# A change to a kernel

A Trainium2 kernel in raw Bass. Each change is traced through the code before it is run; then its result is given, and at the end why.

## The inputs

From the reference program:

~~~python
D_MODEL = 1024
BATCH = 1
SEQ = 512
DEPTH = 1
DEC_BATCH = 8
DEC_SEQ = 1
PAST_LEN = 4096
PAGE_SIZE = 128
MIX_WIDTH = D_MODEL
GM_WIDTH = MIX_WIDTH // 2
CV_WIDTH = MIX_WIDTH - GM_WIDTH
GM_HEADS = 4
GM_HEAD_DIM = GM_WIDTH // GM_HEADS
CHUNK = 128
CV_GROUPS = 4
CONV_WIDTH = 31
IN_COLS = 2 * GM_WIDTH + 2 * CV_WIDTH
N_MEM = 256
XA_HEADS = 4
XA_HEAD_DIM = D_MODEL // XA_HEADS
N_GROUPS = 4
EXPERTS_PER_GROUP = 8
TOP_K_IN_GROUP = 2
EXPERT_FF = D_MODEL // 4
EPS = 1e-6
kernel_name = "hymba_gmlp_conformer_memxattn_hmoe_step"
~~~

The reference program's inputs, by name, type and shape:

~~~text
x_prompt: float32 [1, 512, 1024]
x_sample: float32 [8, 1, 1024]
mem_prompt: float32 [1, 256, 1024]
cache_conv: float32 [1, 8, 30, 512]
cache_mem_k: float32 [1, 8, 256, 4, 256]
cache_mem_v: float32 [1, 8, 256, 4, 256]
norm_mix_g: float32 [1, 1024]
w_in: float32 [1, 1024, 2048]
gm_ln_g: float32 [1, 4, 128]
gm_ln_b: float32 [1, 4, 128]
gm_ws: float32 [1, 4, 128, 128]
gm_bs: float32 [1, 4, 128]
conv_w: float32 [1, 31, 512]
conv_b: float32 [1, 512]
cv_ln_g: float32 [1, 512]
cv_ln_b: float32 [1, 512]
w_out: float32 [1, 1024, 1024]
norm_mem_g: float32 [1, 1024]
norm_xa_g: float32 [1, 1024]
xa_wq: float32 [1, 1024, 1024]
xa_wk: float32 [1, 1024, 1024]
xa_wv: float32 [1, 1024, 1024]
xa_wo: float32 [1, 1024, 1024]
norm_ffn_g: float32 [1, 1024]
router_g: float32 [1, 1024, 4]
router_g_b: float32 [1, 4]
router_e: float32 [1, 1024, 4, 8]
router_e_b: float32 [1, 4, 8]
exp_w1: float32 [1, 4, 8, 1024, 256]
exp_w3: float32 [1, 4, 8, 1024, 256]
exp_w2: float32 [1, 4, 8, 256, 1024]
final_norm_g: float32 [1024]
~~~

## The kernel

This version passes the check below. Parts that the changes do not touch are left out, as marked.

~~~python
from contextlib import ExitStack
import numpy as np
import concourse.bass as bass
from concourse import mybir
F32 = mybir.dt.float32
F32R = mybir.dt.float32r
I32 = mybir.dt.int32
ALU = mybir.AluOpType
ACT = mybir.ActivationFunctionType
AX_X = mybir.AxisListType.X
P = 128
D = 1024
KT_D = D // P
SEQ = 512
NS = 8
T = SEQ + NS
HT = T // 2
R = NS * 4
TILES = [(0, P), (P, P), (2 * P, P), (3 * P, P), (SEQ, NS)]
NT = len(TILES)
GM = 512
HEADS = 4
TAPS = 31
# ... lines 24 to 30 left out
FF = 256
EPS = 1e-6
CHUNK = 2048
SLOT_BYTES = 4 * CHUNK
RAW = 4
BAND = 32
CAP = P // 2
# ... lines 38 to 49 stand in the diff
LIST = BAND
assert COLS <= LIST
RING = 7
ROWS = 4
ROUTE_BY_PE = {"first_pos": 1, "count": 2, "rank": 3, "block": 4, "starts": 5, "place": 6, "ids": 7, "of_slot": 8}
ROUTE_BY_DVE = {"first_hot": 2, "less": 3, "at_place": 4, "at_rank": 5, "over": 6}
TURNS = MORE_ITEMS // 4
EXPERT_BYTES = 3 * SLOT_BYTES
# ... lines 58 to 66 left out
SPREAD = 8
TURNED = [SPREAD - 1 if (q + n // 2) % 2 else 0 for q, r in enumerate(ALL_ROUNDS) for n in range(len(r))]
WHOLE = [p for p in range(EXPERTS) if CAPS[p] == P]
MASK = [TURNED[p] + (P // 2 if p in WHOLE[1::2] else 0) for p in range(EXPERTS)]
# ... lines 71 to 77 stand in the diff
    out, at = [], 0
    while at < len(values):
        n, step = 1, values[at + 1] - values[at] if at + 1 < len(values) else 0
# ... lines 81 to 89 left out
LOGIT_HALVES = [(0, 2 * P), (2 * P, T - 2 * P)]
LOGIT_BAND = P // 2
W_IN_COLS = [1024, 1536, 1280, 1792, 512, 768, 0, 256]
STREAM = ([("x", 0), ("x", 1)] + [("w_in", i) for i in range(8)] + [("mem", 0)]
# ... lines 94 to 101 left out
HOME = [HOMES.get(key, c % RAW) for c, key in enumerate(STREAM)]
BEFORE = [next((b for b in range(c - 1, -1, -1) if HOME[b] == HOME[c]), None) for c in range(len(STREAM))]
AT = {key: c for c, key in enumerate(STREAM)}
WEIGHTS = [key for key in STREAM if key[0][0] == "w"]
# ... lines 106 to 129 left out
    kind, i = WEIGHTS[n]
    if kind in ("wk", "wv"):
        return MM_AT[(kind, i // 2)] + 1
    return MM_AT[("wo", 2 * i + 1, 1) if kind == "wo" else (kind, 2 * i + 1)] + 1
def trunk_kernel(nc, a, outs):
    (y_prompt, y_sample, conv_prompt, conv_sample, gmv_prompt, gmv_sample, mem_k_out, mem_v_out) = outs
# ... lines 136 to 138 left out
    with ExitStack() as ctx:
        def sem(name):
            return ctx.enter_context(nc.semaphore(name))
        base = (nc.sbuf_base + 63) // 64 * 64
# ... lines 143 to 148 left out
        def at(name, shape, dt, offset):
            return nc.alloc_sbuf_tensor_at(name, shape, dt, offset=offset)
        def sb(name, shape, dt=F32):
            return at(name, shape, dt, room(4 * int(np.prod(shape[1:]))))
# ... lines 153 to 202 left out
        ids = sb("ids", [P, COLS], I32)
        gids = sb("gids", [P, COLS], I32)
        of_slot = sb("of_slot", [P, 2, COLS])
        now = sb("now", [P, 2, 2])
        g_idx = sb("g_idx", [P, 2], I32)
        s_idx = sb("s_idx", [P, 2], I32)
# ... lines 209 to 212 left out
        free_at = sb("free_at", [P, TURNS, 2], I32)
        tok_ss = sb("tok_ss", [P, NT])
        diag = at("diag", [P, NT, P], F32, z_at)
        band = sb("band", [P, BAND])
        two_rows = sb("two_rows", [P, NS, NS])
# ... lines 218 to 223 stand in the diff
        cHf = at("cHf", [P, 8, T], F32, ch_at)
        cLf = at("cLf", [P, 8, T], F32, cl_at)
        dw = [at(f"dw{i}", [P, 2, PE_TAPS, BAND], F32, o) for i, o in enumerate((extra_at, v_at))]
        conv_sq = at("conv_sq", [P, 4, T], F32, ch_at + 4 * ROW)
        xs_rows = at("xs_rows", [NS, D], F32, cl_at)
# ... lines 229 to 249 left out
        x2 = at("x2", [P, NT, D], F32, xh_at)
        fin_g = at("fin_g", [P, D], F32, xh_at + 4 * NT * D)
# ... lines 252 to 313 left out
        zone = [raw_at[0] + EXPERT_BYTES * i for i in range(5)]
# ... lines 315 to 319 left out
        w13 = [at(f"w13_{i}", [P, 2, KT_D, FF], F32, o) for i, o in enumerate(w13_at)]
        w2s = [at(f"w2_{i}", [P, 2, D], F32, o) for i, o in enumerate(w2_at)]
        row_hot = at("row_hot", [P, 2, NT, P], F32R, zone[3] + 2 * SLOT_BYTES)
        hot_col = at("hot_col", [P, 2, NT, LIST], F32, s_at)
        hot_no = at("hot_no", [P, 2, NT, LIST], F32R, s_at + 1280)
        hot_two = at("hot_two", [P, 2, NT, 2, LIST], F32, s_at + 2560)
        first_hot = at("first_hot", [P, NT, 2, CAP], F32R, s_at + 2560)
# ... lines 327 to 332 stand in the diff
        yr = [at(f"yr{i}", [P, 2, D], F32, zone[0] + SLOT_BYTES * i) for i in range(NT)]
        yo = [at(f"yo{i}", [P, D], F32, zone[4] + 4096 * i) for i in range(NT - 1)]
        sq_junk = at("sq_junk", [P, D], F32, zone[4] + 4096 * NT)
        PART = D // NS
        N_PARTS = NS * NS
        yr_s, yo_s, fin_gs, sq_junk_s = (at(name, [P, PART], F32, zone[4] + 4096 * (NT - 1) + 512 * i)
                                         for i, name in enumerate(("yr_s", "yo_s", "fin_gs", "sq_junk_s")))
        ps = [ctx.enter_context(nc.psum_tensor(f"ps{i}", [P, 2, 512], F32)) for i in range(4)]
        mm = ps[0:2]
        tv = [ps[2][:, b, :] for b in range(2)]
        ta = [ps[3][:, b, :] for b in range(2)]
# ... lines 344 to 399 left out
        route_made = sem("route_made")
# ... lines 401 to 422 left out
        rs_made = sem("rs_made")
        xe_zero = sem("xe_zero")
# ... lines 425 to 432 stand in the diff
        xv_ready = sem("xv_ready")
        hid_ready = sem("hid_ready")
        gate_ready = sem("gate_ready")
# ... lines 436 to 439 left out
        y_done = sem("y_done")
        y_half = sem("y_half")
        y_ready = sem("y_ready")
        y_stored = [sem(f"y_stored{i}") for i in range(ROWS)]
        pool_waits = sem("pool_waits")
        sp_waits = sem("sp_waits")
        yr_in = [sem(f"yr_in{i}") for i in range(NT)]
        rows_back = sem("rows_back")
        y_sum = sem("y_sum")
        y_total = sem("y_total")
        y_sq = sem("y_sq")
        y_ms = sem("y_ms")
        y_root = sem("y_root")
        y_out = sem("y_out")
        y_saved = sem("y_saved")
        fg_in = sem("fg_in")
# ... lines 456 to 461 left out
        def block_read(eng, n):
            kind, i = WEIGHTS[n]
            if kind in ("wk", "wv") and i % 2 == 0:
                eng.wait_ge(kv_half, (2 if kind == "wv" else 0) + i // 2 + 1)
            else:
                eng.wait_ge(mm_ready, mm_after(n))
        def raw_in(eng, key):
            c = AT[key]
            loads = sum(int(STREAM[i][0] != "x" and STREAM[i] != ("w_in", 0)) for i in range(c + 1) if HOME[i] == HOME[c])
            eng.wait_ge(landed[HOME[c]], 16 * loads)
            return raw[HOME[c]]
        def x_row(eng, j):
# ... lines 474 to 476 left out
            eng.wait_ge(x_landed[j], 16)
            return raw[HOME[AT[("x", j // 2)]]][:, (j % 2) * D:(j % 2 + 1) * D]
# ... lines 479 to 486 stand in the diff
        block = ctx.enter_context(nc.Block())
        @block.sync
        def _(sp):
            def load(c):
                kind, i = STREAM[c]
# ... lines 492 to 565 left out
            def wait(s, value):
                sp.wait_ge(s, value)
                sp.sem_inc(sp_waits, 1)
            def load_half(s, e, h):
                dst = w13[s][:].rearrange("p w k f -> p w (k f)")
                src = (w1, w3)[h]
                sp.dma_start(dst[:, h:h + 1, :], src[bass.ds(e, 1)].rearrange("o p f -> p o f")).then_inc(w13_in[h][s], 16)
# ... lines 573 to 575 left out
            def load_down(s, e):
                sp.dma_start(w2s[s][:].rearrange("p k d -> p (k d)").rearrange("p (o f) -> p o f", o=1),
                             w2[bass.ds(e, 1)].rearrange("o p f -> p o f")).then_inc(w2_in[s], 16)
# ... lines 579 to 599 left out
            load_down(4, 4)
            sp.wait_ge(xe_landed[0], 16)
            load_gate_up(5, 5)
# ... lines 603 to 610 stand in the diff
                        sp.wait_ge(free, q + 1)
                        for p, e in zip(coming, which):
                            load_half(p % RING, e, h)
                        if q == 0 and h == 0:
                            sp.wait_ge(route_by_pe, ROUTE_BY_PE["of_slot"])
                            load_down(5, 5)
                    sp.wait_ge(y_done, q + 1)
                    for p, e in zip(coming, which):
                        load_down(p % RING, e)
            sp.wait_ge(route_made, 4)
            sp.wait_ge(pass_ready, 1)
            loops_n = sp.value_load(more[0:1, 0:1], min_val=1, max_val=TURNS)
            with sp.Fori(0, loops_n) as it:
                for r in range(2):
                    which = [expert_at(it * 4 + (FIXED + 2 * r + n)) for n in range(2)]
                    rounds = sp.value_load(free_at[0:1, bass.ds(it, 1), r:r + 1].rearrange("p t o -> p (t o)"),
                                           min_val=1, max_val=PAIRS + 2 * TURNS)
# ... lines 628 to 654 stand in the diff
            sp.wait_ge(y_saved, 16 * (NT + 1))
            sp.wait_ge(out_stored, 16)
# ... lines 657 to 661 left out
        def _(act):
            act.dma_start(cols[:], a["columns"]).then_inc(params_in, 16)
# ... lines 664 to 675 left out
            def square(k, n0):
                if n0 + k >= 2:
                    act.wait_ge(sq_added, n0 + k - 1)
                act.activation(zt[k % 2][:], xT[:, k, :], ACT.Square).then_inc(sq_ready, 1)
# ... lines 680 to 859 left out
            act.dma_start(gk[:], a["norm_ffn_g"][0].rearrange("(p k) -> p k", k=KT_D)).then_inc(r_in, 16)
            act.dma_start(r_bias[:, 0:NG], a["router_g_b"][0:1, :].broadcast_to([P, NG])).then_inc(r_in, 16)
# ... lines 862 to 874 left out
            act.activation(rs5[:], rs5[:], ACT.Sqrt).then_inc(rs_root, 1)
            for j, (t0, n) in enumerate(TILES):
# ... lines 877 to 879 left out
                for b in range(2):
                    src = take(f"t{j}{b}")
                    act.activation(x2[0:n, j, 512 * b:512 * b + 512], src[0:n, :], ACT.Copy).then_inc(ta_used, 1)
                act.wait_ge(ta_used, TA_AT[f"t{j}1"] + 1)
# ... lines 884 to 893 stand in the diff
            def silu_of(q, j, rs, old=True):
                act.wait_ge(gate_ready, q + 1)
                if old:
# ... lines 897 to 930 stand in the diff
        def _(dve):
            own_n = [0]
            def link(ins):
                own_n[0] += 1
                ins.then_inc(own, 1)
                dve.wait_ge(own, own_n[0])
# ... lines 937 to 1407 left out
            for i in range(2):
                slot_b = slot_f[:, 0, i, :].rearrange("p (t o) -> p t o", o=1).broadcast_to([P, NT, P])
                dve.tensor_tensor(row_hot[:, i], row_n.broadcast_to([P, NT, P]), slot_b, ALU.is_equal).then_inc(hot_ready, 1)
# ... lines 1411 to 1422 left out
            dve.tensor_copy(order[0:1, 0:EXPERTS], mm[0][0:1, 1, EXPERTS:2 * EXPERTS]).then_inc(order_ready, 1)
            dve.wait_ge(route_by_pe, ROUTE_BY_PE["ids"])
            listed = mm[1][:, 0, P:P + COLS]
            link(dve.tensor_scalar(empty[:], listed, 0.0, float(NOBODY), ALU.is_equal, ALU.mult))
# ... lines 1427 to 1438 stand in the diff
            items = count_to[0:1, 0:OVER].rearrange("p (m o) -> p m o", o=1).broadcast_to([1, OVER, EXPERTS])
            ends_b = through[0:1].rearrange("p (o e) -> p o e", o=1).broadcast_to([1, OVER, EXPERTS])
# ... lines 1441 to 1443 left out
            total = through[0:1, EXPERTS - 1:EXPERTS]
# ... lines 1445 to 1448 left out
            def gate_of(q, j, rs, old=True):
                dve.wait_ge(silu_ready, q + 1)
                dve.wait_ge(hid_ready, q + 1)
                if old:
                    dve.wait_ge(at_done, q)
                dve.scalar_tensor_tensor(gated[:], ta[1][:, 0:FF], rs, silu[:], ALU.mult, ALU.mult).then_inc(gated_ready, 1)
            def act_columns_out(q, old=True):
                dve.wait_ge(at_done, q + 1)
                if old:
                    dve.wait_ge(y_done, q)
                dve.tensor_copy(aT[:], ta[0][:, 0:2 * P].rearrange("p (k t) -> p k t", k=2)).then_inc(at_ready, 1)
            def rows_out(q, i, weight):
                for b in range(2):
# ... lines 1462 to 1508 stand in the diff
            def open_tv(name):
                assert TV_ORDER[tv_n[0]] == name, (name, TV_ORDER[tv_n[0]])
# ... lines 1511 to 1592 left out
            for m in range(2, 16):
# ... lines 1594 to 1600 left out
                if m >= 12:
                    if m == 12:
                        pe.wait_ge(z_act, 8)
                    for j in ((0, 1), (2, 3), (4,), ())[m - 12]:
                        t0, n = TILES[j]
# ... lines 1606 to 1609 left out
            def mem_turned(i):
                slot = raw_in(pe, ("mem", 0))
                out = open_tv(f"mem{i}")
                for kk in range(2):
                    for t in range(2):
                        c = t * D + (2 * i + kk) * P
# ... lines 1616 to 1622 stand in the diff
                    for c in range(4):
                        last = pe.matmul(out[r // 2][c * BAND:(c + 1) * BAND, r % 2, :], dw[c // 2][rows, c % 2, k - V_TAPS, :],
                                         glu[rows, c, k:k + SEQ], start=k == V_TAPS, stop=k == TAPS - 1)
# ... lines 1626 to 1629 left out
                pe.wait_ge(glu_ready, 4)
                pe.wait_ge(dw_ready, 4)
# ... lines 1632 to 1638 stand in the diff
                for r in range(4):
                    rows = slice(r * BAND, (r + 1) * BAND)
                    for c in range(4):
# ... lines 1642 to 1648 stand in the diff
                pe.wait_ge(convs_done, 4)
                o = open_tv("cs")
# ... lines 1651 to 1884 left out
            pe.matmul(mm[1][:, 1, EXPERTS:2 * EXPERTS], over_b, through_of[:], start=True, stop=True).then_inc(route_by_pe, 1)
# ... lines 1886 to 1899 left out
            def slot_lists():
                pe.wait_ge(rs_hot_ready, 2)
                listed(ta[0], lambda n, i, j: hot_two[0:n, i, j].rearrange("p w c -> p (w c)"), lambda x: x.bitcast(F32))
            def gathered_columns(i, gathers):
                pe.wait_ge(xe_landed[i], 16 * gathers)
                rows = xe[i][:].rearrange("s (p k) -> s k p", k=KT_D)
# ... lines 1906 to 1914 stand in the diff
                for h, ready in enumerate((gate_ready, hid_ready)):
                    for s, count in loads:
                        pe.wait_ge(w13_in[h][s], count * 16)
# ... lines 1918 to 1924 stand in the diff
                        between()
            def act_columns(q, old=True):
                pe.wait_ge(gated_ready, q + 1)
                if old:
                    pe.wait_ge(at_ready, q)
                rows = gated[:].rearrange("s (p k) -> s k p", k=2)
                for k in range(2):
                    last = turn(ta[0][:, k * P:(k + 1) * P], rows[:, k, :])
                last.then_inc(at_done, 1)
            def down(q, loads, old=True):
                pe.wait_ge(at_ready, q + 1)
                if old:
                    pe.wait_ge(y_ready, q * 2)
                for s, count in loads:
                    pe.wait_ge(w2_in[s], count * 16)
                cap = P // len(loads)
                for b in range(2):
                    c = slice(512 * b, 512 * b + 512)
                    for k in range(2):
                        for n, (s, _) in enumerate(loads):
                            half = slice(n * cap, (n + 1) * cap)
                            last = pe.matmul(mm[1][half, b, :], aT[:, k, half], w2s[s][:, k, c], start=k == 0, stop=k == 1)
                    last.then_inc((y_half, y_done)[b], 1)
            def slots_of(q):
                return [(p % RING, p // RING + 1) for p in ROUNDS[q]]
            kept_busy(ta[1][:, 0:P], 6)
# ... lines 1951 to 1979 stand in the diff
        def _(pool):
            def wait(s, value):
                pool.wait_ge(s, value)
                pool.sem_inc(pool_waits, 1)
            pool.memset(ident[:], 0.0).then_inc(pool_made, 1)
            pool.wait_ge(pool_made, 1)
            pool.affine_select(out=ident[:], in_=ident[:], compare_op=ALU.not_equal, fill=1.0, base=0,
                               pattern=[[-1, P]], channel_multiplier=1).then_inc(pool_made, 1)
            pool.memset(upper[:], 1.0).then_inc(pool_made, 1)
            pool.wait_ge(pool_made, 3)
            pool.affine_select(out=upper[:], in_=upper[:], compare_op=ALU.is_gt, fill=0.0, base=0,
                               pattern=[[1, P]], channel_multiplier=-1).then_inc(pool_made, 1)
            pool.memset(two_rows[:], 0.0).then_inc(pool_made, 1)
            pool.memset(same_token[:], 1.0).then_inc(pool_made, 1)
            pool.wait_ge(pool_made, 6)
            for i in range(2):
                pool.wait_ge(pool_made, 6 + 2 * i)
                pool.affine_select(out=two_rows[:], in_=two_rows[:], compare_op=ALU.not_equal, fill=1.0, base=-NS * i,
                                   pattern=[[-2 * NS, NS], [-1, NS]], channel_multiplier=1).then_inc(pool_made, 1)
                pool.affine_select(out=same_token[:], in_=same_token[:], compare_op=ALU.is_ge, fill=0.0, base=(NS - 1) * i,
                                   pattern=[[NS * (2 * i - 1), NS], [0, NS]], channel_multiplier=1 - 2 * i).then_inc(pool_made, 1)
            pool.wait_ge(consts_in, 16 * 6)
            pool.affine_select(out=wsT[:], in_=wsT[:], compare_op=ALU.is_ge, fill=0.0, base=0,
                               pattern=[[0, HEADS], [1, P]], channel_multiplier=-1).then_inc(masked, 1)
# ... lines 2004 to 2013 left out
            for h in range(HEADS):
# ... lines 2015 to 2019 left out
                pool.dma_start(qb[h % 2][:], q_rows[h:h + 1].broadcast_to([P, NS, XH_DIM])).then_inc(qb_in[h % 2], 16)
# ... lines 2021 to 2025 left out
            pool.iota(prio[:], pattern=[[-1, 8]], base=8, channel_multiplier=0,
                      allow_small_or_imprecise_dtypes=True).then_inc(route_made, 1)
            for row, values in ((rank_row, [BY_RANK.index(p) for p in range(EXPERTS)]),
                                (first_row, [FIRST[p] + CAPS[p] - OVER_FIRST + (MASK[p] << MASK_AT) for p in BY_RANK]),
                                (cap_row, [CAPS[p] for p in BY_RANK]), (place_cap, CAPS)):
# ... lines 2031 to 2037 stand in the diff
                pool.memset(key_row[:, e:e + 1], -float((e + 1) * STATIC_KEY))
            pool.iota(key_row[:, STATIC:], pattern=[[-1, EXPERTS - STATIC]], base=EXPERTS - STATIC - 1, channel_multiplier=0,
                      allow_small_or_imprecise_dtypes=True)
            pool.iota(token_no[:], pattern=[[P, NT]], base=-NO_TOKEN, channel_multiplier=1,
                      allow_small_or_imprecise_dtypes=True)
            pool.iota(part_no[:], pattern=[[0, 1]], base=0, channel_multiplier=1,
                      allow_small_or_imprecise_dtypes=True).then_inc(route_made, 1)
            pool.iota(ident_no[:], pattern=[[1, 2], [2 * P, NT]], base=1, channel_multiplier=2,
                      allow_small_or_imprecise_dtypes=True).then_inc(route_made, 1)
            for b in range(P // BAND):
                pool.iota(row_to[:, b * BAND:(b + 1) * BAND].rearrange("p (g r) -> p g r", g=SPREAD),
                          pattern=[[1, SPREAD], [SPREAD, BAND // SPREAD]], base=b * BAND, channel_multiplier=0,
                          allow_small_or_imprecise_dtypes=True)
            pool.iota(count_to[:], pattern=[[1, LIST]], base=0, channel_multiplier=0,
                      allow_small_or_imprecise_dtypes=True).then_inc(route_made, 1)
            add_squares(1, 7)
            pool.wait_ge(tv_ready, TV_AT["r2"] + 1)
            pool.memset(xe[0][:], 0.0).then_inc(xe_zero, 1)
            pool.memset(xe[1][:], 0.0).then_inc(xe_zero, 1)
            def gather(i, index):
                pool.indirect_dma_start(out=xe[i][:], out_offset=None, in_=x_rows,
                                        in_offset=bass.IndirectOffsetOnAxis(ap=index, axis=0),
                                        bounds_check=T - 1, oob_is_err=False).then_inc(xe_landed[i], 16)
            def scatter(i, index):
                pool.indirect_dma_start(out=y_rows, out_offset=bass.IndirectOffsetOnAxis(ap=index, axis=0),
                                        in_=xe[i][:], in_offset=None, bounds_check=2 * T - 1,
                                        oob_is_err=False).then_inc(y_stored[i], 16)
# ... lines 2065 to 2068 left out
            gather(0, first_gids[:])
            pool.wait_ge(gids_ready, 2)
            gather(1, gids[:, 1:2])
            pool.wait_ge(pass_ready, 1)
# ... lines 2073 to 2105 stand in the diff
        ("conv_sample", (1, NS, PAST, GM)), ("gmv_prompt", (1, 1, P, GM)), ("gmv_sample", (1, NS, 1, GM)),
        ("mem_k_prompt", (1, 1, MEM, HEADS, XH_DIM)), ("mem_v_prompt", (1, 1, MEM, HEADS, XH_DIM))]
def laid_out(inputs):
# ... lines 2109 to 2111 left out
        if kind in ("wk", "wv"):
# ... lines 2113 to 2139 left out
        "final_g_parts": np.tile(inputs["final_norm_g"].reshape(NS, D // NS), (NS, 1)),
# ... lines 2141 to 2156 left out
~~~

## The check

Each version is built for the chip and then run in the instruction-level simulator with its race detector on. The run must end, and the outputs must be finite and agree with the reference within bounds. A version can fail by a data race, a semaphore race, a deadlock, NaN or inf, wrong values, a read of memory that it has not written, or a refusal by the build. The simulator fills memory that was never written with NaN and refuses most reads of bytes that still belong to an earlier tile.

## Change 1, to the kernel above

~~~diff
--- before.py
+++ after.py
@@ -38,12 +38,15 @@
 SINGLES = 4
 STATIC = 7
 ROUNDS = []
-for kind in "PPPPSPPPSQSPQS":
+for kind in "PPPPSPPPSQSQSP":
     p = ROUNDS[-1][-1] + 1 if ROUNDS else 0
     ROUNDS.append(tuple(range(p, p + {"S": 1, "P": 2, "Q": 4}[kind])))
 PAIRS = len(ROUNDS)
 FIXED = 28
-assert ROUNDS[-1][-1] + 1 == FIXED and PAIRS % 2 == 0
+assert ROUNDS[-1][-1] + 1 == FIXED
+LATE = PAIRS - 1
+LATE_PLACES = ROUNDS[LATE]
+LOOP_J = (LATE % 2, (LATE + 1) % 2)
 OVER = 2 * T // CAP
 MORE_ITEMS = EXPERTS - FIXED + OVER
 COLS = PAIRS + MORE_ITEMS // 2 + 2
@@ -71,7 +74,11 @@
 MASK_AT = 13
 assert max(MASK) < P and P * 2 ** 6 == 1 << MASK_AT
 ROUND_OF = {p: q for q, r in enumerate(ROUNDS) for p in r}
-FREE_AT = [max(ROUND_OF[FIXED + 2 * r + n - RING] for n in range(2)) + 1 for r in range(2)]
+BEFORE_LOOP = LATE_PLACES[0]
+LOOP_SLOTS = [(BEFORE_LOOP + n) % RING for n in range(4)]
+LATE_SLOTS = [(BEFORE_LOOP + 4 + n) % RING for n in range(2)]
+assert len(LATE_PLACES) == 2
+FREE_AT = [max(ROUND_OF[BEFORE_LOOP + 2 * r + n - RING] for n in range(2)) + 1 for r in range(3)]
 OVER_BLOCK = 2 * len(ALL_ROUNDS)
 STEP_LIMIT = 1 << 15
 def runs_of(values):
@@ -218,6 +225,7 @@
         same_token = sb("same_token", [NS * NS, NS, NS])
         cs = sb("cs", [P, 4, NS])
         fin_ss = sb("fin_ss", [P, NT])
+        late_no = sb("late_no", [P, 1])
         first_gids = sb("first_gids", [P, 1], I32)
         first_no = sb("first_no", [P, NT, 2], F32R)
         token_no = sb("token_no", [P, NT])
@@ -327,6 +335,11 @@
         run_sum = at("run_sum", [P, NT - 1, EXPERTS], F32, ch_at + 6912)
         xe = [at(f"xe{i}", [P, D], F32, o) for i, o in enumerate((rstd_at, z_at, glu_at, glu_at + 4096))]
         xeT = [at(f"xeT{i}", [P, KT_D, P], F32, ch_at + 4096 * i) for i in range(2)]
+        xeT.append(at("xeT2", [P, KT_D, P], F32, zone[4]))
+        token_row = at("token_row", [P, T], F32, zone[4] + 2 * 4096)
+        hot_late = at("hot_late", [P, SEQ], F32, zone[4] + 3 * 4096)
+        hot_s = at("hot_s", [P, NS, NS * NS], F32, zone[4] + 4 * 4096 + 2048)
+        hot_s_own = at("hot_s_own", [P, NS, NS * NS + 1], F32, zone[4] + 4 * 4096 + 2048)
         silu = at("silu", [P, FF], F32, s_at)
         gated = at("gated", [P, FF], F32, s_at + 1024)
         aT = at("aT", [P, 2, P], F32, s_at + 2048)
@@ -425,8 +438,8 @@
         out_stored = sem("out_stored")
         w13_in = [[sem(f"w13_in{i}_{h}") for i in range(RING)] for h in range(2)]
         w2_in = [sem(f"w2_in{i}") for i in range(RING)]
-        gi_made = sem("gi_made")
-        si_made = sem("si_made")
+        idx_made = sem("idx_made")
+        y_pair = sem("y_pair")
         xe_landed = [sem(f"xe_landed{i}") for i in range(ROWS)]
         xt_done = sem("xt_done")
         xa_ready = sem("xa_ready")
@@ -479,8 +492,13 @@
         w1 = a["exp_w1"][0].rearrange("g e (p k) f -> (g e) p (k f)", k=KT_D)
         w3 = a["exp_w3"][0].rearrange("g e (p k) f -> (g e) p (k f)", k=KT_D)
         w2 = a["exp_w2"][0].rearrange("g e (p k) f -> (g e) p (k f)", k=2)
-        LOOP_ROWS = (PAIRS % ROWS, (PAIRS + 1) % ROWS)
+        LOOP_ROWS = (LATE % ROWS, (LATE + 1) % ROWS)
+        LATE_ROWS = (LATE + 2) % ROWS
+        def late_sums(t):
+            return (mm[0], ps[2], mm[1], mm[0])[t]
         def scattered(i, q):
+            return len(range(i, q, ROWS)) + int(i == LATE_ROWS)
+        def gathered(i, q):
             return len(range(i, q, ROWS))
         def values_done(eng, i):
             eng.wait_ge(tv_ready, TV_AT["or0" if i in (0, 1, 4, 5) else "or1"] + 1)
@@ -603,8 +621,8 @@
             def expert_at(p):
                 return sp.value_load(order[0:1, bass.ds(p, 1)], min_val=0, max_val=EXPERTS - 1)
             sp.wait_ge(order_ready, 1)
-            for q, places in enumerate(ROUNDS):
-                coming = [p + RING for p in places if p + RING < FIXED]
+            for q, places in enumerate(ROUNDS[:LATE]):
+                coming = [p + RING for p in places if p + RING < BEFORE_LOOP]
                 if coming:
                     which = [expert_at(p) for p in coming]
                     for h, free in enumerate((gate_ready, hid_ready)):
@@ -628,27 +646,35 @@
                     for h, free in enumerate((gate_ready, hid_ready)):
                         wait(free, rounds)
                         for n in range(2):
-                            load_half(2 * r + n, which[n], h)
+                            load_half(LOOP_SLOTS[2 * r + n], which[n], h)
                     wait(y_done, rounds)
                     for n in range(2):
-                        load_down(2 * r + n, which[n])
-            sp.wait_ge(y_done, PAIRS)
-            sp.dma_start(fin_g[:], a["final_norm_g"].rearrange("(o d) -> o d", o=1).broadcast_to([P, D])).then_inc(fg_in, 16)
-            sp.dma_start(fin_gs[0:N_PARTS], a["final_g_parts"]).then_inc(fg_in, 16)
+                        load_down(LOOP_SLOTS[2 * r + n], which[n])
+            which = [expert_at(p) for p in LATE_PLACES]
+            for h, free in enumerate((gate_ready, hid_ready)):
+                sp.wait_ge(free, FREE_AT[2])
+                for i, e in zip(LATE_SLOTS, which):
+                    load_half(i, e, h)
+            sp.wait_ge(y_done, FREE_AT[2])
+            for i, e in zip(LATE_SLOTS, which):
+                load_down(i, e)
             for i in range(ROWS):
                 if i in LOOP_ROWS:
-                    wait(y_stored[i], loops_n * 16 + 16 * scattered(i, PAIRS))
+                    wait(y_stored[i], loops_n * 16 + 16 * scattered(i, LATE))
                 else:
-                    sp.wait_ge(y_stored[i], 16 * scattered(i, PAIRS))
+                    sp.wait_ge(y_stored[i], 16 * scattered(i, LATE))
             sp.sem_inc(rows_back, 1)
             rows = y_rows.rearrange("(t k) d -> t k d", k=2)
             for t, (t0, n) in enumerate(TILES[:4]):
                 sp.dma_start(yr[t][:], rows[t0:t0 + n]).then_inc(yr_in[t], 16)
-            sp.wait_ge(y_out, 1)
+                if t == 1:
+                    sp.dma_start(fin_g[:], a["final_norm_g"].rearrange("(o d) -> o d", o=1).broadcast_to([P, D])).then_inc(fg_in, 16)
+                    sp.dma_start(fin_gs[0:N_PARTS], a["final_g_parts"]).then_inc(fg_in, 16)
+            for t, (t0, n) in enumerate(TILES[:3]):
+                sp.wait_ge(y_out, t + 1)
+                sp.dma_start(y_prompt[0, t0:t0 + n, :], yo[t][:]).then_inc(y_saved, 16)
+            sp.wait_ge(y_out, 4)
             sp.dma_start(y_sample[:, 0, :].rearrange("t (c f) -> (t c) f", f=PART), yo_s[0:N_PARTS]).then_inc(y_saved, 16)
-            for t, (t0, n) in enumerate(TILES[:3]):
-                sp.wait_ge(y_out, t + 2)
-                sp.dma_start(y_prompt[0, t0:t0 + n, :], yo[t][:]).then_inc(y_saved, 16)
             t0, n = TILES[3]
             sp.wait_ge(y_out, 5)
             sp.dma_start(y_prompt[0, t0:t0 + n, 0:512], yo[3][:, 0:512]).then_inc(y_saved, 16)
@@ -884,10 +910,10 @@
                 act.dma_start(x_rows[t0:t0 + n, :], x2[0:n, j, :]).then_inc(x_stored, 16)
             act.wait_ge(g_dif, 2)
             act.activation(w_ex[:, 0, :], w_ex[:, 0, :], ACT.Exp).then_inc(g_exp, 1)
-            def columns_left(q, j, old=True):
+            def columns_left(q, j, read=None):
                 act.wait_ge(xt_done, q + 1)
-                if old:
-                    act.wait_ge(hid_ready, q - 1)
+                if read is not None:
+                    act.wait_ge(hid_ready, read)
                 for k in range(4):
                     last = act.activation(xeT[j][:, k, :], tv[0][:, k * P:(k + 1) * P], ACT.Copy, scale=gk[:, k:k + 1])
                 last.then_inc(xa_ready, 1)
@@ -897,34 +923,44 @@
                     act.wait_ge(gated_ready, q)
                 act.activation(silu[:], mm[0][:, j, 0:FF], ACT.Silu, scale=rs).then_inc(silu_ready, 1)
             act.wait_ge(r_in, 48)
-            columns_left(0, 0, False)
+            columns_left(0, 0)
             act.wait_ge(gids_ready, 3)
-            for q in range(PAIRS):
+            for q in range(LATE):
                 silu_of(q, q % 2, of_slot[:, 0, q:q + 1], q >= 1)
-                if q + 1 < PAIRS:
-                    columns_left(q + 1, (q + 1) % 2, q + 1 >= 2)
+                if q + 1 < LATE:
+                    columns_left(q + 1, (q + 1) % 2, q if q >= 1 else None)
+            columns_left(LATE, 2, LATE)
             act.wait_ge(pass_ready, 1)
             loops_n = act.value_load(more[0:1, 0:1], min_val=1, max_val=MORE_ITEMS // 4)
             with act.Fori(0, loops_n) as it:
-                columns_left(it * 2 + PAIRS, 0)
+                columns_left(it * 2 + (LATE + 1), LOOP_J[0], it * 2 + (LATE - 1))
                 act.wait_ge(rs_made, it + 1)
-                silu_of(it * 2 + PAIRS, 0, now[:, 0, 0:1])
-                columns_left(it * 2 + (PAIRS + 1), 1)
-                silu_of(it * 2 + (PAIRS + 1), 1, now[:, 0, 1:2])
+                silu_of(it * 2 + LATE, LOOP_J[0], now[:, 0, 0:1])
+                columns_left(it * 2 + (LATE + 2), LOOP_J[1], it * 2 + LATE)
+                silu_of(it * 2 + (LATE + 1), LOOP_J[1], now[:, 0, 1:2])
+            silu_of(loops_n * 2 + LATE, LOOP_J[0], of_slot[:, 0, LATE:LATE + 1])
             act.activation(pmax[:, 0, 0:1], ones[:, 0:1], ACT.Sqrt)
             act.wait_ge(rows_back, 1)
             act.dma_start(yr_s[:], y_rows[2 * SEQ:2 * T].rearrange("r (c f) -> (r c) f", f=PART)).then_inc(yr_in[4], 16)
-            act.wait_ge(y_total, 1)
+            def squares(t):
+                act.wait_ge(y_sum, t + 1)
+                if t == 3:
+                    act.wait_ge(y_sq, 3)
+                elif t:
+                    act.wait_ge(y_sq, t)
+                act.activation(sq_junk[:], x2[:, t, :], ACT.Square, accum_out=fin_ss[:, t:t + 1]).then_inc(y_sq, 1)
+            def root_of(ss, n):
+                act.wait_ge(y_ms, n)
+                act.activation(ss, ss, ACT.Sqrt).then_inc(y_root, 1)
+            for t in range(3):
+                squares(t)
+                root_of(fin_ss[:, t:t + 1], t + 1)
+            act.wait_ge(y_total, 5)
             act.activation(sq_junk_s[0:N_PARTS], ta[1][0:N_PARTS, 0:PART], ACT.Square,
                            accum_out=fin_ss[0:N_PARTS, 4:5]).then_inc(y_sq, 1)
-            act.wait_ge(y_ms, 1)
-            act.activation(fin_ss[0:N_PARTS, 4:5], fin_ss[0:N_PARTS, 4:5], ACT.Sqrt).then_inc(y_root, 1)
-            for t in range(4):
-                act.wait_ge(y_sum, t + 1)
-                act.wait_ge(y_sq, t + 1)
-                act.activation(sq_junk[:], x2[:, t, :], ACT.Square, accum_out=fin_ss[:, t:t + 1]).then_inc(y_sq, 1)
-                act.wait_ge(y_ms, t + 2)
-                act.activation(fin_ss[:, t:t + 1], fin_ss[:, t:t + 1], ACT.Sqrt).then_inc(y_root, 1)
+            squares(3)
+            root_of(fin_ss[0:N_PARTS, 4:5], 4)
+            root_of(fin_ss[:, 3:4], 5)
             act.wait_ge(y_out, 6)
             act.dma_start(y_prompt[0, TILES[3][0]:SEQ, 512:D], yo[3][:, 512:D]).then_inc(y_saved, 16)
         @block.vector
@@ -1427,12 +1463,12 @@
             link(dve.scalar_tensor_tensor(ids[:], listed, -1.0, empty[:], ALU.add, ALU.add))
             dve.tensor_scalar(gids[:], ids[:], 1, None, ALU.arith_shift_right).then_inc(gids_ready, 1)
             gk_b = gk[:, 4:8].rearrange("p (k o) -> p k o", o=1).broadcast_to([P, 4, P])
-            def columns_right(q, j, old=True):
+            def columns_right(q, j, read=None):
                 dve.wait_ge(xt_done, q + 1)
-                if old:
-                    dve.wait_ge(hid_ready, q - 1)
+                if read is not None:
+                    dve.wait_ge(hid_ready, read)
                 dve.tensor_tensor(xeT[j][:, 4:8, :], tv[1].rearrange("p (k t) -> p k t", k=4), gk_b, ALU.mult).then_inc(xv_ready, 1)
-            columns_right(0, 0, False)
+            columns_right(0, 0)
             dve.wait_ge(route_by_pe, ROUTE_BY_PE["of_slot"])
             dve.tensor_copy(of_slot[:], ta[0][:, 0:2 * LIST].rearrange("p (w c) -> p w c", w=2)[:, :, 0:COLS]).then_inc(gids_ready, 1)
             link(dve.tensor_copy(through[:], mm[1][:, 1, EXPERTS:2 * EXPERTS]))
@@ -1462,47 +1498,65 @@
                     dve.wait_ge((y_half, y_done)[b], q + 1)
                     half = xe[i][:, 512 * b:512 * b + 512]
                     dve.scalar_tensor_tensor(half, mm[1][:, b, :], weight, half, ALU.mult, ALU.add).then_inc(y_ready, 1)
-            for q in range(PAIRS):
+            for q in range(LATE):
                 gate_of(q, q % 2, of_slot[:, 0, q:q + 1], q >= 1)
-                if q + 1 < PAIRS:
-                    columns_right(q + 1, (q + 1) % 2, q + 1 >= 2)
+                if q + 1 < LATE:
+                    columns_right(q + 1, (q + 1) % 2, q if q >= 1 else None)
                 act_columns_out(q, q >= 1)
                 rows_out(q, q % ROWS, of_slot[:, 1, q:q + 1])
+            columns_right(LATE, 2, LATE)
             loops_n = dve.value_load(more[0:1, 0:1], min_val=1, max_val=MORE_ITEMS // 4)
             with dve.Fori(0, loops_n) as it:
-                columns_right(it * 2 + PAIRS, 0)
+                columns_right(it * 2 + (LATE + 1), LOOP_J[0], it * 2 + (LATE - 1))
                 dve.wait_ge(rs_made, it + 1)
-                gate_of(it * 2 + PAIRS, 0, now[:, 0, 0:1])
-                columns_right(it * 2 + (PAIRS + 1), 1)
-                act_columns_out(it * 2 + PAIRS)
-                rows_out(it * 2 + PAIRS, LOOP_ROWS[0], now[:, 1, 0:1])
-                gate_of(it * 2 + (PAIRS + 1), 1, now[:, 0, 1:2])
-                act_columns_out(it * 2 + (PAIRS + 1))
-                rows_out(it * 2 + (PAIRS + 1), LOOP_ROWS[1], now[:, 1, 1:2])
-            def add_experts(t):
-                dve.wait_ge(yr_in[t], 16)
-                dve.tensor_tensor(x2[:, t, :], yr[t][:, 0, :], yr[t][:, 1, :], ALU.add).then_inc(y_sum, 1)
-            def root_of_mean(mean, n, total):
-                dve.tensor_scalar(mean, total, 1.0 / D, 4.0 * EPS, ALU.mult, ALU.add).then_inc(y_ms, 1)
+                gate_of(it * 2 + LATE, LOOP_J[0], now[:, 0, 0:1])
+                columns_right(it * 2 + (LATE + 2), LOOP_J[1], it * 2 + LATE)
+                act_columns_out(it * 2 + LATE)
+                rows_out(it * 2 + LATE, LOOP_ROWS[0], now[:, 1, 0:1])
+                gate_of(it * 2 + (LATE + 1), LOOP_J[1], now[:, 0, 1:2])
+                act_columns_out(it * 2 + (LATE + 1))
+                rows_out(it * 2 + (LATE + 1), LOOP_ROWS[1], now[:, 1, 1:2])
+            dve.wait_ge(route_made, 6)
+            link(dve.tensor_copy(late_no[:], gids[:, LATE:LATE + 1]))
+            dve.tensor_scalar(hot_late[:], token_row[:, 0:SEQ], late_no[:, 0:1], None, ALU.is_equal)
+            of_sample = token_row[:, SEQ:T].rearrange("p (o t) -> p o t", o=1).broadcast_to([P, NS, NS])
+            own_parts = hot_s_own[:, :, 0:NS * NS].rearrange("p c (t e) -> p c t e", e=NS)[:, :, :, 0]
+            dve.tensor_scalar(own_parts, of_sample, late_no[:, 0:1], None, ALU.is_equal)
+            late = loops_n * 2 + LATE
+            gate_of(late, LOOP_J[0], of_slot[:, 0, LATE:LATE + 1])
+            act_columns_out(late)
+            rows_out(late, LATE_ROWS, of_slot[:, 1, LATE:LATE + 1])
+            def add_late(t):
+                dve.wait_ge(y_pair, t + 1)
+                dve.wait_ge(y_total, t + 1)
+                row = x2[:, t, :].rearrange("p (b f) -> p b f", b=2)
+                dve.tensor_tensor(row, late_sums(t)[:], row, ALU.add).then_inc(y_sum, 1)
+            def mean_of(ss, total):
+                dve.tensor_scalar(ss, total, 1.0 / D, 4.0 * EPS, ALU.mult, ALU.add).then_inc(y_ms, 1)
+            def factor_of(ss, n):
                 dve.wait_ge(y_root, n)
-                link(dve.reciprocal(mean, mean))
-            def normed(t):
-                dve.wait_ge(y_sq, t + 2)
-                root_of_mean(fin_ss[:, t:t + 1], t + 2, fin_ss[:, t:t + 1])
-                for b in range(2 if t == 3 else 1):
-                    c = slice(512 * b, 512 * b + 512) if t == 3 else slice(0, D)
-                    dve.scalar_tensor_tensor(yo[t][:, c], x2[:, t, c], fin_ss[:, t:t + 1], fin_g[:, c],
-                                             ALU.mult, ALU.mult).then_inc(y_out, 1)
-            add_experts(0)
+                link(dve.reciprocal(ss, ss))
+            def normed(t, c):
+                dve.scalar_tensor_tensor(yo[t][:, c], x2[:, t, c], fin_ss[:, t:t + 1], fin_g[:, c],
+                                         ALU.mult, ALU.mult).then_inc(y_out, 1)
+            add_late(0)
             dve.wait_ge(fg_in, 32)
-            dve.wait_ge(y_total, 2)
-            root_of_mean(fin_ss[0:N_PARTS, 4:5], 1, ta[0][0:N_PARTS, 0:1])
+            for t in range(3):
+                add_late(t + 1)
+                dve.wait_ge(y_sq, t + 1)
+                mean_of(fin_ss[:, t:t + 1], fin_ss[:, t:t + 1])
+                factor_of(fin_ss[:, t:t + 1], t + 1)
+                normed(t, slice(0, D))
+            dve.wait_ge(y_total, 6)
+            mean_of(fin_ss[0:N_PARTS, 4:5], ta[0][0:N_PARTS, 0:1])
+            dve.wait_ge(y_sq, 5)
+            mean_of(fin_ss[:, 3:4], fin_ss[:, 3:4])
+            factor_of(fin_ss[0:N_PARTS, 4:5], 4)
             dve.scalar_tensor_tensor(yo_s[0:N_PARTS], ta[1][0:N_PARTS, 0:PART], fin_ss[0:N_PARTS, 4:5], fin_gs[0:N_PARTS],
                                      ALU.mult, ALU.mult).then_inc(y_out, 1)
-            for t in range(4):
-                if t + 1 < 4:
-                    add_experts(t + 1)
-                normed(t)
+            factor_of(fin_ss[:, 3:4], 5)
+            for b in range(2):
+                normed(3, slice(512 * b, 512 * b + 512))
         @block.tensor
         def _(pe):
             tv_n, ta_n = [0], [0]
@@ -1616,7 +1670,7 @@
                         last = turn(out[:, (2 * kk + t) * P:(2 * kk + t + 1) * P], slot[:, c:c + P])
                 last.then_inc(tv_ready, 1)
             MEM_AT = {V_TAPS + 6: 2, V_TAPS + 8: 3}
-            LATE = 3
+            LAST_TAPS = 3
             def conv_taps():
                 def one_tap(k, r):
                     rows = slice(r * BAND, (r + 1) * BAND)
@@ -1632,7 +1686,7 @@
                 for k in range(V_TAPS, TAPS):
                     if k in MEM_AT:
                         mem_turned(MEM_AT[k])
-                    if k < TAPS - LATE:
+                    if k < TAPS - LAST_TAPS:
                         for r in range(4):
                             one_tap(k, r)
                 pe.wait_ge(part_done, 4 * V_TAPS)
@@ -1642,7 +1696,7 @@
                         pe.matmul(out[r // 2][c * BAND:(c + 1) * BAND, r % 2, :], ident[rows, rows], conv[rows, c, 0:SEQ],
                                   start=False, stop=False)
                 for g in range(2):
-                    for k in range(TAPS - LATE, TAPS):
+                    for k in range(TAPS - LAST_TAPS, TAPS):
                         for r in (2 * g, 2 * g + 1):
                             last = one_tap(k, r)
                     last.then_inc(mm_ready, 1)
@@ -1906,9 +1960,10 @@
                 for k in range(KT_D):
                     last = turn(tv[k // 4][:, (k % 4) * P:(k % 4 + 1) * P], rows[:, k, :])
                 last.then_inc(xt_done, 1)
-            def hidden(q, j, loads, old=True, between=None):
-                pe.wait_ge(xa_ready, q + 1)
-                pe.wait_ge(xv_ready, q + 1)
+            def hidden(q, j, loads, old=True, between=None, turned=None):
+                n_turned, columns = turned or (q + 1, xeT[j])
+                pe.wait_ge(xa_ready, n_turned)
+                pe.wait_ge(xv_ready, n_turned)
                 if old:
                     pe.wait_ge(gated_ready, q - 1)
                 cap = P // len(loads)
@@ -1918,7 +1973,7 @@
                     for k in range(KT_D):
                         for n, (s, _) in enumerate(loads):
                             half = slice(n * cap, (n + 1) * cap)
-                            last = pe.matmul((mm[0][half, j, 0:FF], ta[1][half, 0:FF])[h], xeT[j][:, k, half], w13[s][:, h, k, :],
+                            last = pe.matmul((mm[0][half, j, 0:FF], ta[1][half, 0:FF])[h], columns[:, k, half], w13[s][:, h, k, :],
                                              start=k == 0, stop=k == KT_D - 1)
                     last.then_inc(ready, 1)
                     if between and h == 0:
@@ -1951,29 +2006,54 @@
             pe.wait_ge(tv_used, len(TV_ORDER))
             gathered_columns(0, 1)
             kept_busy(ta[1][:, 0:P], 4)
-            for q in range(PAIRS):
+            for q in range(LATE):
                 hidden(q, q % 2, slots_of(q), q >= 2, slot_lists if q == 0 else None)
-                if q + 1 < PAIRS:
+                if q + 1 < LATE:
                     gathered_columns((q + 1) % ROWS, (q + 1) // ROWS + 1)
                 act_columns(q, q >= 1)
                 down(q, slots_of(q), q >= 1)
+            gathered_columns(LATE_ROWS, gathered(LATE_ROWS, LATE) + 1)
             pe.wait_ge(pass_ready, 1)
             loops_n = pe.value_load(more[0:1, 0:1], min_val=1, max_val=MORE_ITEMS // 4)
+            pe.wait_ge(xa_ready, LATE + 1)
+            pe.wait_ge(xv_ready, LATE + 1)
             with pe.Fori(0, loops_n) as it:
-                slots = [(0, it + 5), (1, it + 5)]
-                gathered_columns(LOOP_ROWS[0], it + (PAIRS // ROWS + 1))
-                hidden(it * 2 + PAIRS, 0, slots)
-                gathered_columns(LOOP_ROWS[1], it + ((PAIRS + 1) // ROWS + 1))
-                act_columns(it * 2 + PAIRS)
-                down(it * 2 + PAIRS, slots)
-                slots = [(2, it + 5), (3, it + 5)]
-                hidden(it * 2 + (PAIRS + 1), 1, slots)
-                act_columns(it * 2 + (PAIRS + 1))
-                down(it * 2 + (PAIRS + 1), slots)
+                slots = [(i, it + ((BEFORE_LOOP + n) // RING + 1)) for n, i in enumerate(LOOP_SLOTS)]
+                gathered_columns(LOOP_ROWS[0], it + (LATE // ROWS + 1))
+                hidden(it * 2 + LATE, LOOP_J[0], slots[0:2], turned=(it * 2 + (LATE + 2), xeT[LOOP_J[0]]))
+                gathered_columns(LOOP_ROWS[1], it + ((LATE + 1) // ROWS + 1))
+                act_columns(it * 2 + LATE)
+                down(it * 2 + LATE, slots[0:2])
+                hidden(it * 2 + (LATE + 1), LOOP_J[1], slots[2:4], turned=(it * 2 + (LATE + 3), xeT[LOOP_J[1]]))
+                act_columns(it * 2 + (LATE + 1))
+                down(it * 2 + (LATE + 1), slots[2:4])
+            late = loops_n * 2 + LATE
+            slots = [(i, (BEFORE_LOOP + 4 + n) // RING + 1) for n, i in enumerate(LATE_SLOTS)]
+            hidden(late, LOOP_J[0], slots, turned=(LATE + 1, xeT[2]))
+            act_columns(late)
+            down(late, slots)
+            def late_rows(t, b):
+                return pe.matmul(late_sums(t)[:, b, :], hot_late[:, t * P:(t + 1) * P], xe[LATE_ROWS][:, 512 * b:512 * b + 512],
+                                 start=True, stop=True)
+            pe.wait_ge(y_ready, loops_n * 4 + (2 * LATE + 1))
+            late_rows(0, 0)
+            late_rows(1, 0)
+            pe.wait_ge(y_ready, loops_n * 4 + (2 * LATE + 2))
+            late_rows(0, 1).then_inc(y_total, 1)
+            late_rows(1, 1).then_inc(y_total, 1)
+            for t in (2, 3):
+                if t == 3:
+                    pe.wait_ge(y_sum, 1)
+                for b in range(2):
+                    last = late_rows(t, b)
+                last.then_inc(y_total, 1)
             pe.wait_ge(yr_in[4], 16)
-            pe.matmul(ta[1][0:N_PARTS, 0:PART], two_rows[:].rearrange("p t c -> p (t c)"), yr_s[:], start=True,
-                      stop=True).then_inc(y_total, 1)
-            pe.wait_ge(y_sq, 1)
+            pe.matmul(ta[1][0:N_PARTS, 0:PART], two_rows[:].rearrange("p t c -> p (t c)"), yr_s[:], start=True, stop=False)
+            for c in range(NS):
+                last = pe.matmul(ta[1][0:N_PARTS, 0:PART], hot_s[:, c, :], xe[LATE_ROWS][:, c * PART:(c + 1) * PART], start=False,
+                                 stop=c == NS - 1)
+            last.then_inc(y_total, 1)
+            pe.wait_ge(y_sq, 4)
             pe.matmul(ta[0][0:N_PARTS, 0:1], same_token[:].rearrange("p t c -> p (t c)"), fin_ss[0:N_PARTS, 4:5], start=True,
                       stop=True).then_inc(y_total, 1)
         @block.gpsimd
@@ -2031,7 +2111,7 @@
                 for n0, n, value, step in runs_of(values):
                     pool.iota(row[:, n0:n0 + n], pattern=[[step, n]], base=value, channel_multiplier=0,
                               allow_small_or_imprecise_dtypes=True)
-            pool.iota(free_at[:, 1:, :], pattern=[[2, TURNS - 1], [1, 2]], base=PAIRS + 1, channel_multiplier=0)
+            pool.iota(free_at[:, 1:, :], pattern=[[2, TURNS - 1], [1, 2]], base=LATE + 1, channel_multiplier=0)
             for r in range(2):
                 pool.iota(free_at[:, 0, r:r + 1], pattern=[[0, 1]], base=FREE_AT[r], channel_multiplier=0)
             for e in range(STATIC):
@@ -2073,33 +2153,42 @@
             for i in range(2, ROWS):
                 pool.memset(xe[i][:], 0.0).then_inc(xe_zero, 1)
             pool.wait_ge(xe_zero, ROWS)
-            for q in range(PAIRS):
+            scatter(LATE_ROWS, ids[:, LATE:LATE + 1])
+            for q in range(LATE):
                 pool.wait_ge(xt_done, q + 1)
-                i = (q + 2) % ROWS
-                if q + 2 >= ROWS:
+                i, column = (q + 2) % ROWS, q + 2 + int(q + 2 >= LATE)
+                if scattered(i, q + 2):
                     pool.wait_ge(y_stored[i], 16 * scattered(i, q + 2))
-                gather(i, gids[:, q + 2:q + 3])
+                gather(i, gids[:, column:column + 1])
+                if q == LATE - 1:
+                    pool.wait_ge(y_stored[LATE_ROWS], 16 * scattered(LATE_ROWS, LATE))
+                    gather(LATE_ROWS, gids[:, LATE:LATE + 1])
                 pool.wait_ge(y_ready, 2 * (q + 1))
                 scatter(q % ROWS, ids[:, q:q + 1])
+            pool.memset(hot_s[:], 0.0).then_inc(route_made, 1)
+            pool.iota(token_row[:], pattern=[[1, T]], base=0, channel_multiplier=0,
+                      allow_small_or_imprecise_dtypes=True).then_inc(route_made, 1)
             loops_n = pool.value_load(more[0:1, 0:1], min_val=1, max_val=MORE_ITEMS // 4)
             with pool.Fori(0, loops_n) as it:
-                wait(y_ready, it * 4 + 2 * PAIRS)
+                wait(y_ready, it * 4 + 2 * LATE)
                 pool.tensor_copy(now[:], of_slot[:, :, bass.ds(it * 2 + PAIRS, 2)]).then_inc(rs_made, 1)
                 for i in LOOP_ROWS:
-                    wait(xe_landed[i], it * 16 + 16 * (scattered(i, PAIRS) + 1))
-                    wait(y_stored[i], it * 16 + 16 * scattered(i, PAIRS))
-                pool.tensor_copy(g_idx[:], gids[:, bass.ds(it * 2 + (PAIRS + 2), 2)]).then_inc(gi_made, 1)
-                pool.tensor_copy(s_idx[:], ids[:, bass.ds(it * 2 + PAIRS, 2)]).then_inc(si_made, 1)
-                wait(gi_made, it + 1)
-                wait(si_made, it + 1)
+                    wait(xe_landed[i], it * 16 + 16 * (gathered(i, LATE) + 1))
+                    wait(y_stored[i], it * 16 + 16 * scattered(i, LATE))
+                pool.tensor_copy(g_idx[:], gids[:, bass.ds(it * 2 + (PAIRS + 2), 2)]).then_inc(idx_made, 1)
+                pool.tensor_copy(s_idx[:], ids[:, bass.ds(it * 2 + PAIRS, 2)]).then_inc(idx_made, 1)
+                wait(idx_made, it * 2 + 2)
                 for j, i in enumerate(LOOP_ROWS):
-                    wait(y_ready, it * 4 + (2 * PAIRS + 2 * (j + 1)))
+                    wait(y_ready, it * 4 + (2 * LATE + 2 * (j + 1)))
                     scatter(i, s_idx[:, j:j + 1])
                 for j, i in enumerate(LOOP_ROWS):
-                    wait(y_stored[i], it * 16 + 16 * (scattered(i, PAIRS) + 1))
+                    wait(y_stored[i], it * 16 + 16 * (scattered(i, LATE) + 1))
                     gather(i, g_idx[:, j:j + 1])
             for i in LOOP_ROWS:
-                wait(xe_landed[i], loops_n * 16 + 16 * (scattered(i, PAIRS) + 1))
+                wait(xe_landed[i], loops_n * 16 + 16 * (gathered(i, LATE) + 1))
+            for t in range(4):
+                pool.wait_ge(yr_in[t], 16)
+                pool.tensor_tensor(x2[:, t, :], yr[t][:, 0, :], yr[t][:, 1, :], ALU.add).then_inc(y_pair, 1)
 _IN = ["x_prompt", "x_sample", "mem_prompt", "cache_conv", "gm_ln_g", "gm_ln_b", "gm_ws", "gm_bs", "norm_ffn_g", "router_g",
        "router_g_b", "router_e", "router_e_b", "exp_w1", "exp_w3", "exp_w2", "final_norm_g"]
 _OUT = [("y_prompt", (1, SEQ, D)), ("y_sample", (NS, 1, D)), ("conv_prompt", (1, 1, PAST, GM)),
~~~

### Trace

1. Hunks in order.
- Constants: new `ROUNDS` string; `LATE`=13, `LOOP_J`=(1,0), `BEFORE_LOOP`=26, `LOOP_SLOTS`=[5,6,0,1], `LATE_SLOTS`=[2,3].
- Buffers: `late_no`; `xeT2`, `token_row`, `hot_late`, `hot_s`, `hot_s_own` in `zone[4]`.
- Semaphores: `idx_made` and `y_pair` replace `gi_made` and `si_made`.
- Helpers: `LOOP_ROWS`=(1,2), `LATE_ROWS`=3, `late_sums`, `scattered`, `gathered`.
- SP: slot loads, late loads, `fin_g` moved, store order.
- ACT and DVE: column waits, late round, one-hot rows, reordered norm tail.
- PE: rename to `LAST_TAPS`, `turned`, late round, `late_rows`, sample sum.
- Pool: zero scatter, late gather, `hot_s`, `token_row`, pair adds.

2. Rounds: places 0-7 are rounds 0-3, then 8, (9,10), (11,12), (13,14), 15, (16-19), 20, (21-24), 25, and (26,27) is round 13. `FREE_AT` = [11,12,12].
Do the load counts fit? Slots 5 and 6 hold 5,12,19 and 6,13,20, so the loop's first load is number 4 = 26//7+1. Slots 0 and 1 hold four places each, so number 5 = 28//7+1. Slots 2 and 3 end with places 23 and 24 (round 11, freed at 12), and the late load is number 5 = 30//7+1. At `it`=1, `free_at` gives 14 and 15, after loop rounds 13 and 14. The counts agree.

3. Pool row buffers. The zero scatter of `xe[3]` follows `pool.wait_ge(xe_zero, ROWS)`.
- q=1: the gather into `xe[3]` waits `y_stored[3]`≥16, the zero scatter.
- q=11: `xe[1]`, column 14, waits 48 (rounds 1,5,9).
- q=12: `xe[2]`, column 15, waits 48. The late gather waits 64 (zero scatter, rounds 3,7,11).

PE waits 4 gathers on `xe[3]` and `it`+4 on rows 1 and 2, matching. The late gather is issued before the pool's `y_ready`≥26 wait, so no cycle forms with PE.

4. Transposes. `xt_done` 14 is the late round, and 15 and 16 are the loop's first trip. ACT and DVE wait q+1 = 14, 15, 16. Can `tv` be overwritten early? `pe.wait_ge(xa_ready, LATE + 1)` and its `xv_ready` twin stand before the loop, and `turned` waits `it*2+15` and `it*2+16` inside it. `xeT[1]` is last read in round 11 (`hid_ready` 12 = `LATE - 1`) and `xeT[0]` in round 12 (13). At `it`=1 the waits are 14 and 15. These lines close it.

5. `zone[4]` offsets: `xeT2` 0-4096, `token_row` 8192-10272, `hot_late` 12288-14336, sample parts 16384-18432, `hot_s` 18432-20480, `sq_junk` from 20480. The lines defining `w13_at` and `w2_at` are left out. Slot 4 is last used by place 25, round 12. `xeT2` is written after `hid_ready`≥13, and the pool writes `hot_s` and `token_row` after `y_ready`≥26. `yo[0]`, `yo[2]` and `yo[3]` reuse these bytes only after `y_total` waits and after DVE's `route_made`≥6 block. `yr[0..3]` are loaded after every scatter has landed. `hot_s_own` spans 2080 bytes, 32 into `sq_junk`, but its highest written element is 7·65+56 = 511, short of the overlap.

6. PSUM. The late `hidden` writes `mm[0]` bank 1 and `ta[1]`; `act_columns(late-1)` already waited for the earlier gate. `late_rows(0,·)` writes `mm[0]` and `late_rows(1,·)` writes `ps[2]` after `y_ready`≥2·late+1, which lies behind the silu, the gate and the column copies. t=2 writes `mm[1]` after 2·late+2, when both `rows_out` halves have read it. t=3 rewrites `mm[0]` after `pe.wait_ge(y_sum, 1)`. `add_late` takes one PSUM input on DVE. The pool add touches SBUF only. No bank is shared unordered.

7. Tail counts.
- `y_total`: 1-4 for tiles, 5 for the sample sum, 6 for the token sum.
- `y_sq`: 1-3, sample 4, tile 3 is 5. PE waits 4, DVE waits 5.
- `y_ms` and `y_root`: 1-3, sample 4, tile 3 is 5.
- `y_out`: 1-3, sample 4, halves 5 and 6, as SP and ACT wait.

`add_late(3)` needs `y_total` 4, which needs only `y_sum` 1. DVE overwrites `fin_ss[0:64, 4:5]` after `y_total`≥6, when PE has read it. The removed `sp.wait_ge(y_done, PAIRS)` is replaced by the `y_stored` waits ahead of the `fin_g` load. Every wait has its increment.

8. Values. The late slots' rows in `y_rows` are zero, and `hot_late[p, t]` = (`late_no[p]` == t) adds the row of `xe[3]` to its token. For samples, element c·65+t·8 = c·64+(t·8+c), which is output partition t·8+c for part c, the layout of `yo_s`. Empty slots match no token, and their rows were zeroed or hold earlier finite rows. The arithmetic holds by address.

9. Writers of new names. `late_no` is written through `link` before use. `token_row` and the `hot_s` memset raise `route_made` from 4 to 6, and DVE waits 6. `hot_late` and `own_parts` carry no increment; PE reads them after `y_ready` increments from later DVE instructions. The Trainium skill, in "PSUM — Partial Sum Buffer", calls the VectorE queue strict FIFO but does not state completion order. Between them DVE waits `at_done`, which follows its own completed `gate_of`, so the gap is a whole round trip through PE.

10. Under which name are the bytes of `hot_s` written? Both tensors are allocated at `zone[4] + 4 * 4096 + 2048`. The sequence is fixed by semaphores:
- `pool.memset(hot_s[:], 0.0)` writes all 512 elements as `hot_s`.
- `dve.tensor_scalar(own_parts, ...)` writes 64 elements per partition as `hot_s_own`.
- `pe.matmul(ta[1][0:N_PARTS, 0:PART], hot_s[:, c, :], ...)` reads them as `hot_s`.

At c=0 the read covers elements 0-63, of which 0, 8, …, 56 were last written under `hot_s_own`. Nothing rewrites them as `hot_s`. No printed line of the passing version reads under one name what another name wrote; `cHf` and `cLf` share offsets with other buffers, but their uses are left out. By the check's rule on bytes that hold another tile's data, this read is the one exposed, on every schedule and for any routing.

11. Weighing. Steps 2-8 close with matching counts and no cycle. The un-incremented DVE writes of step 9 are at most a possible race, and they sit behind several semaphore hops. The aliased read of step 10 is met on every run, near the end, at the first `hot_s` matmul. If the simulator lets two names at one offset share bytes freely, the version should pass, since nothing else was found. The forecast is a refused read of `hot_s`.

Verdict before the run: it reads memory that it has not written, or goes out of bounds (chance of passing: 38 in 100).

### Result

The version read memory that it had not written, or went out of bounds.

~~~text
RuntimeError: Attempt to read data for sbuf tensor hot_s_226 (id: 183) accessed memory that's potentially conflicting with
  - hot_s_own_227 (line 157, 
~~~

## Trying a fix

Step 10 found this: `hot_s_226` is the tensor that the first `hot_s[:, c, :]` matmul reads, and `hot_s_own_227` is the name at the same offset whose `own_parts` write took elements 0, 8, up to 56. The marks have to be written as `hot_s`.

~~~diff
--- before.py
+++ after.py
@@ -340,5 +340,4 @@
         hot_late = at("hot_late", [P, SEQ], F32, zone[4] + 3 * 4096)
         hot_s = at("hot_s", [P, NS, NS * NS], F32, zone[4] + 4 * 4096 + 2048)
-        hot_s_own = at("hot_s_own", [P, NS, NS * NS + 1], F32, zone[4] + 4 * 4096 + 2048)
         silu = at("silu", [P, FF], F32, s_at)
         gated = at("gated", [P, FF], F32, s_at + 1024)
@@ -1520,7 +1519,7 @@
             link(dve.tensor_copy(late_no[:], gids[:, LATE:LATE + 1]))
             dve.tensor_scalar(hot_late[:], token_row[:, 0:SEQ], late_no[:, 0:1], None, ALU.is_equal)
-            of_sample = token_row[:, SEQ:T].rearrange("p (o t) -> p o t", o=1).broadcast_to([P, NS, NS])
-            own_parts = hot_s_own[:, :, 0:NS * NS].rearrange("p c (t e) -> p c t e", e=NS)[:, :, :, 0]
-            dve.tensor_scalar(own_parts, of_sample, late_no[:, 0:1], None, ALU.is_equal)
+            for c in range(NS):
+                own_part = hot_s[:, c, :].rearrange("p (t e) -> p t e", e=NS)[:, :, c]
+                dve.tensor_scalar(own_part, token_row[:, SEQ:T], late_no[:, 0:1], None, ALU.is_equal)
             late = loops_n * 2 + LATE
             gate_of(late, LOOP_J[0], of_slot[:, 0, LATE:LATE + 1])
~~~

Eight writes now set `hot_s` elements c·64 + t·8 + c under the name that the memset and the matmuls use, the same 64 addresses as before. The 32 bytes into `sq_junk` go too. The writes keep their place after `route_made` 6 and before the late `y_ready` increments, so no count changes. The remaining risk is a fault in the late round or the tail that the refused read hid. Chance of passing: 80 in 100.

The patched version passed the check.

The run confirms that `hot_s`, cleared, marked and read under one name, is accepted, and that no second fault shows; the patched version was not run on a chip. The eight writes set the same elements to the same values as before, so the patch settles ownership for the check and leaves the result as it was. It gives up the single broadcast write for eight smaller ones and adds no wait. No part of the change's plan is lost.

## Why change 1 failed

The rule comes from the check and the message: most reads under one tensor's name, this matmul's among them, are refused where another tensor wrote the bytes last, even if the bytes are the intended ones. Before the change neither name existed, and step 10 found no printed read of this kind. Order was not the fault: `route_made` puts the memset before the DVE write, and PE reads after `y_ready` increments of later DVE instructions, though the DVE write has no increment of its own. Only the checker is shown to object; a chip was not run.

The trace in hindsight. Step 10 decided it, and steps 5 and 9 hold on the span of 2080 bytes and the writers of the new names. The result settles step 11's doubt: two names at one offset do not share bytes freely. The patched version keeps the DVE writes of step 9 without increments, so the checker does not count them as a race; that settles nothing about the chip. Step 5 rested on left-out lines for `w13_at` and `w2_at` when it tied slot 4 to `zone[4]`. Step 8 guessed that empty slots match no token, since the value of `NOBODY` is not printed. Step 10 could not see the uses of `cHf` and `cLf`.

To carry over. When a change allocates two tensors over the same SBUF bytes, check that each read uses the name under which its bytes were last written. Slices or a `rearrange` view of one tensor reach the same elements without a second owner.
